# A change to a kernel

A Trainium2 kernel in Tile. Each change is traced through the code before it is run; then its result is given, and at the end why.

## The inputs

From the reference program:

~~~python
D_MODEL = 1024
BATCH = 1
SEQ = 256
DEPTH = 2
CHUNK = 64
N_MEM = 256
D_MIX = D_MODEL
D_GLA = D_MIX // 2
D_SGU = D_MIX - D_GLA
GLA_HEADS = 4
D_QK = D_GLA // 2
GLA_DK = D_QK // GLA_HEADS
GLA_DV = D_GLA // GLA_HEADS
GATE_RANK = 16
GATE_TEMP = 16.0
SGU_GROUPS = 4
SGU_BLOCK = 128
SGU_CH = D_SGU // SGU_GROUPS
XATTN_HEADS = 4
XATTN_DH = D_MODEL // XATTN_HEADS
N_EXPERTS = 16
N_EXPERT_GROUPS = 4
EXPERTS_PER_GROUP = N_EXPERTS // N_EXPERT_GROUPS
TOP_K = 2
D_EXPERT = D_MODEL // 2
DN_ALPHA = (2.0 * DEPTH) ** 0.25
DN_BETA = (8.0 * DEPTH) ** -0.25
LN_EPS = 1e-5
RMS_EPS = 1e-6
D_IN = 2 * D_QK + 2 * D_GLA + GATE_RANK + 2 * D_SGU
DEPTH_2 = 1
F32 = jnp.float32
EPS = 1e-6
PLE_DIM = 256
A_HEADS = 8
A_HEAD_DIM = 64
A_WIDTH = A_HEADS * A_HEAD_DIM
MOBA_BLOCK = 256
MOBA_TOPK = 3
MOBA_QCHUNK = 16
SSD_D_INNER = D_MODEL
SSD_HEAD_DIM = 64
SSD_HEADS = SSD_D_INNER // SSD_HEAD_DIM
SSD_GROUPS = 2
SSD_D_STATE = 128
SSD_CONV = 4
SSD_CHUNK = 256
MOE_GROUPS = 4
OFF_Q = 0
def setup_inputs(seed=0):
    out = dict(first_inputs(seed))
    for name, value in second_inputs(seed + 1).items():
        if name != "x":
            out[name + "_2"] = value
    return out
def setup_inputs(seed=0):
    import zlib
    import numpy as np
    out = dict(_drawn_inputs(seed))
    spreads = {}
    factors = {'d_skip_2': 5.133,
     'ssd_norm_g_2': 3.056,
     'ffn_norm_g_2': 2.682,
     'b_rg_2': 4.382,
     'b_re_2': 8.0,
     'final_norm_g_2': 2.857}
    for name, (base, spread) in spreads.items():
        noise = np.random.default_rng([zlib.crc32(name.encode()), seed]).standard_normal(out[name].shape)
        drawn = base * np.exp(spread * noise) if base else spread * noise
        out[name] = jnp.asarray(drawn.astype(out[name].dtype))
    for name, factor in factors.items():
        out[name] = (out[name] * factor).astype(out[name].dtype)
    return out
~~~

## The kernel

This version passes the check below. Parts that the changes do not touch are left out, as marked.

~~~python
from contextlib import nullcontext
import concourse.bass as bass
import concourse.tile as tile
from concourse import mybir
F32 = mybir.dt.float32
F32R = mybir.dt.float32r
I32 = mybir.dt.int32
BF16 = mybir.dt.bfloat16
AF = mybir.ActivationFunctionType
OP = mybir.AluOpType
AX = mybir.AxisListType
PSUM = bass.MemoryType.PSUM
T = 256
D = 1024
KT = D // 128
NE = 16
CAP = 64
ALPHA = 4.0 ** 0.25
NEG = -1.0e30
class Net:
    def __init__(self, tc, aps, cap=CAP, fallback=True, layers=2, bufs=(7, 6, 9, 2), flex=(1, 2, 2), late=2,
                 hp=("ln", "xm"), ao=1, plat=7, an=((0, 4), (0, 5), 0)):
        self.hp = hp
        self.ao = ao
        self.plat = plat
        self.an = an
        self.late = late
        self.flex = flex
        self.early = {}
        self.ready = {}
        self.due = []
        self.bufs = bufs
        self.layers = layers
        self.tc, self.nc, self.a = tc, tc.nc, aps
        self.cap = cap
        self.fallback = fallback
    def t8(self, name, shape=None, dtype=F32):
        return self.sb.tile(shape or [128, 2, 1024], dtype, tag="t8", name=name, bufs=self.NT8)
    def s2(self, name, shape, dtype=F32):
        return self.sb.tile(shape, dtype, tag="s2", name=name, bufs=6)
    def sm(self, name, shape, dtype=F32, bufs=2):
        return self.sb.tile(shape, dtype, tag=name, name=name, bufs=bufs)
    def const(self, name, shape, dtype=F32):
        return self.sb.tile(shape, dtype, tag="c_" + name, name=name, bufs=1)
    def acc(self, shape, name="acc"):
        return self.ps.tile(shape, F32, tag="y", name=name, bufs=4)
    def rp(self, shape, name="rp"):
        return self.ps.tile(shape, F32, tag="r", name=name, bufs=4)
    def mm(self, out, l, r, start, stop):
        return self.nc.tensor.matmul(out, lhsT=l, rhs=r, start=start, stop=stop, skip_group_check=True)
    def pin(self, ins):
        self.tc.keep_in_program_order(ins)
        return ins
    def mmp(self, *a):
        return self.pin(self.mm(*a))
    def flip(self, out, a):
        return self.pin(self.nc.tensor.transpose(out, a, self.ident))
    def tt(self, out, a, b, op):
        return self.nc.vector.tensor_tensor(out, a, b, op=op)
    def mul(self, out, a, b):
        return self.tt(out, a, b, OP.mult)
    def add(self, out, a, b):
        self.tt(out, a, b, OP.add)
    def stt(self, out, a, s, b, op0, op1, **k):
        return self.nc.vector.scalar_tensor_tensor(out, a, s, b, op0=op0, op1=op1, **k)
    def ts(self, out, a, s1, s2, op0, op1=None):
        if op1 is None:
            return self.nc.vector.tensor_scalar(out, a, s1, None, op0=op0)
        return self.nc.vector.tensor_scalar(out, a, s1, s2, op0=op0, op1=op1)
    def act(self, out, a, f, **k):
        return self.nc.scalar.activation(out, a, f, **k)
    def cp(self, out, a):
        return self.nc.scalar.activation(out, a, AF.Copy)
    def rsqrt(self, out, v, eps, scale=1.0, near=False):
        n = v.shape[-1]
        (self.nc.vector if near else self.nc.gpsimd).tensor_scalar(out, v, scale, eps, op0=OP.mult, op1=OP.add)
        self.nc.gpsimd.tensor_tensor(out, out, self.mhalf[:, :n], op=OP.pow)
    def bcast(self, ap1, n):
        return bass.AP(tensor=ap1.tensor, offset=ap1.offset, ap=[[0, 128], [1, n]])
    def setup(self):
        nc = self.nc
        self.ident = self.const("ident", [128, 128])
        self.mhalf = self.const("mhalf", [128, 16])
        d = self.jp = self.s2("jp", [128, 128])
        nc.gpsimd.iota(d, pattern=[[1, 128]], base=0, channel_multiplier=-1,
                       allow_small_or_imprecise_dtypes=True)
        self.ts(self.ident, d, 0.0, None, OP.is_equal)
        nc.vector.memset(self.mhalf, -0.5)
    def setup1(self):
        nc, d = self.nc, self.jp
        self.upinc = self.const("upinc", [128, 128])
        self.ones = self.const("ones", [128, 128])
        self.later = self.const("later", [128, 128])
        self.half = self.const("half", [128, 2])
        self.iot = self.const("iot", [128, CAP])
        self.slot = self.const("slot", [128, 1])
        self.tri4 = self.const("tri4", [128, 4, 4])
        nc.vector.memset(self.ones, 1.0)
        self.upb = self.const("upb", [128, 128], BF16)
        self.ts(self.upb, d, 0.0, None, OP.is_gt)
        self.oneb = self.const("oneb", [128, 128], BF16)
        nc.vector.memset(self.oneb, 1.0)
        self.ts(self.upinc, d, 0.0, None, OP.is_ge)
        self.ts(self.later, d, 0.0, 1.0 / 16.0, OP.is_lt, OP.mult)
        nc.vector.memset(self.later[64:128, 0:64], 0.0)
        nc.vector.memset(self.half, 0.0)
        nc.vector.memset(self.half[0:64, 0:1], 1.0 / 16.0)
        nc.vector.memset(self.half[64:128, 1:2], 1.0 / 16.0)
        self.side = self.const("side", [128, 2])
        self.ts(self.side, self.half, 16.0, None, OP.mult)
        self.i2 = self.const("i2", [128, 64])
        self.add(self.i2, self.ident[:, 0:64], self.ident[:, 64:128])
        nc.gpsimd.iota(self.iot, pattern=[[1, CAP]], base=1, channel_multiplier=0,
                       allow_small_or_imprecise_dtypes=True)
        if self.cap < CAP:
            nc.vector.memset(self.iot[:, self.cap:], -1.0)
        scr = self.s2("scr", [128, 128])
        self.stt(scr[:, 0:64], self.i2, 1.0, self.iot, OP.mult, OP.mult, accum_out=self.slot)
        e = self.s2("e4", [128, 4, 4])
        nc.gpsimd.iota(e, pattern=[[-1, 4], [1, 4]], base=0, channel_multiplier=0,
                       allow_small_or_imprecise_dtypes=True)
        self.ts(self.tri4, e, 0.0, -1.0e-37, OP.is_lt, OP.mult)
    def load(self, W, k0, segs, nk=4):
        n = sum(s[1] for s in segs)
        raw = self.sb.tile([128, nk, n], F32, tag="raw", name="raw", bufs=self.NRAW)
        o = 0
        for c0, w in segs:
            self.tc.keep_in_program_order(self.nc.sync.dma_start(
                raw[:, :, o:o + w], W[k0 * 128:(k0 + nk) * 128, c0:c0 + w].rearrange("(k p) f -> p k f", p=128)))
            o += w
        return raw
    def piece(self, W, k0, segs, nk=4):
# ... lines 133 to 135 left out
        raw = self.early.pop(key, None)
# ... lines 137 to 141 left out
        for j in range(0, nk, gr):
            hl = self.sb.tile([128, 2, gr, n], F32R, tag="hl", name="whl", bufs=self.NHL)
# ... lines 144 to 146 left out
    def ahead(self, split, items):
        for i, (W, k0, segs, nk) in enumerate(items):
            key = W.tensor.name, W.offset, k0, segs[0][0]
            if i < split:
                self.ready[key] = self.piece(W, k0, segs, nk)
            else:
                self.early[key] = self.load(W, k0, segs, nk)
    def preload(self, i, Wg, Wu, Wd):
        r, t = self.NRAW, self.flex[i]
        self.rooms = ["raw"] * 2 + ["t8"] + ["raw"] * 4 + ["t8"] + ["raw"] * (r - 6) + ["hl"] * self.NHL + ["t8"] * (1 + t)
        self.round = ["raw"] * 3 + ["vec"] + ["raw"] * (r - 3) + ["hl"] * self.NHL + ["t8"] * t
        self.loaded = 0
        todo = [(w, e, h) for p in range(2) for w in (0, 1) for h in range(2) for e in (2 * p, 2 * p + 1)]
        todo += [(2, e, h) for h in range(2) for e in range(2)]
        self.experts = {}
        for key in todo[:len(self.rooms)]:
            self.experts[key] = self.expert_load((Wg, Wu, Wd), *key)
    def expert_load(self, W, w, e, h):
        i = self.loaded
        room = self.rooms[i] if i < len(self.rooms) else self.round[(i - len(self.rooms)) % len(self.round)]
        self.loaded += 1
        k, f = (8, 512) if w < 2 else (4, 1024)
        n = {"raw": self.NRAW, "hl": self.NHL, "t8": self.NT8, "vec": 1}[room]
        raw = self.sb.tile([128, k // 2, f], F32, tag=room, name="we", bufs=n)
        self.tc.keep_in_program_order(self.nc.sync.dma_start(
            raw, W[w][e].rearrange("(p k) f -> p k f", k=k)[:, h * (k // 2):(h + 1) * (k // 2), :]))
        return raw
    def expert(self, W, w, e, h):
        key = w, e, h
        return self.experts.pop(key) if key in self.experts else self.expert_load(W, w, e, h)
    def split(self, hi, lo, src):
        self.cp(hi, src)
        return self.tt(lo, src, hi.bitcast(F32), OP.subtract)
    def urgent(self, what):
        return self.tc.high_priority() if what in self.hp else nullcontext()
    def after(self, ins):
        return self.tc.issue_after(ins) if ins else nullcontext()
    def proj(self, x, W, segs, tok=(), feat=(), kt=KT):
        xh, xl = x
        A = {(tt, i): self.acc([128, n]) for i, (c, n) in enumerate(tok) for tt in range(2)}
        Fp = [self.acc([128, 2, T], "facc") for _ in range((len(feat) + 1) // 2)]
        nk = min(kt, 4 if sum(s[1] for s in segs) <= 512 else 2)
        for kh in range(kt // nk):
            w = self.piece(W, kh * nk, segs, nk)
            for tt in range(2):
                for j in range(nk):
                    kk = kh * nk + j
                    f, l = kk == 0, kk == kt - 1
                    sh, sl = xh[:, kk, tt * 128:(tt + 1) * 128], xl[:, kk, tt * 128:(tt + 1) * 128]
                    hi, lo = w[j]
                    for i, (c, n) in enumerate(tok):
                        self.mm(A[tt, i], sh, hi[:, c:c + n], f, False)
                        self.mm(A[tt, i], sh, lo[:, c:c + n], False, False)
                    for i, (c, n) in enumerate(tok):
                        self.mm(A[tt, i], sl, hi[:, c:c + n], False, l)
            for b, c in enumerate(feat):
                for j in range(nk):
                    kk = kh * nk + j
                    hi, lo = w[j]
                    o = Fp[b // 2][:, b % 2, :]
                    self.mm(o, hi[:, c:c + 128], xh[:, kk, :], kk == 0 and b % 2 == 0, False)
                    self.mm(o, hi[:, c:c + 128], xl[:, kk, :], False, False)
                    self.mm(o, lo[:, c:c + 128], xh[:, kk, :], False, kk == kt - 1)
        return A, Fp
    def transpose_split(self, src, kt=KT, name="xT"):
        r = self.t8(name + "h", [128, kt, T], F32R), self.t8(name + "l", [128, kt, T], F32R)
        with self.urgent("ts"):
            for c in range(kt // 4):
                for tt in range(2):
                    self.turn(r, src, tt, c)
        return r
    def vec(self, aps):
        v = self.sb.tile([128, 2, D], F32, tag="vec", name="vec", bufs=1)
        for i, a in enumerate(aps):
            n = 1
            for s in a.shape:
                n *= s
            self.nc.gpsimd.dma_start(v[:, i, :n], self.bcast(a, n))
        return v
    def layer_norm(self, x, l, i, at_once=False):
        nc = self.nc
        v = self.vec([self.a["ln_g"][l, i], self.a["ln_b"][l, i]])
        r = self.t8("xTh", [128, KT, T], F32R), self.t8("xTl", [128, KT, T], F32R)
        gb = self.cols[:, 0, i], self.cols[:, 1, i]
        tmp = {}
        def part(tt, c, A):
            with self.urgent("ln"):
                return steps(tt, c, A)
        def steps(tt, c, A):
            o = [x[:, tt, i * 512:(i + 1) * 512] for i in range(2)]
            if c == 0:
                tmp[tt] = self.sm("st", [128, 2, 6])
            st = tmp[tt]
            with self.after(tmp.get("first")):
                if at_once:
                    self.stt(o[c], o[c], ALPHA, A, OP.mult, OP.add, accum_out=st[:, 0, c:c + 1])
                else:
                    self.stt(o[c], o[c], ALPHA, A, OP.mult, OP.add)
                    nc.vector.bn_stats(st[:, c, :], o[c])
            if c == 0:
                return
            mv = self.sm("mv", [128, 2])
            rs = self.sm("rs", [128, 1])
            if at_once:
                self.ts(mv[:, 0:1], st[:, 0, 0:1], st[:, 0, 1:2], -1.0 / D, OP.add, OP.mult)
                tmp["first"] = self.ts(mv[:, 1:2], mv[:, 0:1], 0.03125, None, OP.mult).ins
                ss = self.sm("ss", [128, 1])
                self.act(r[1][:, :, tt * 128:(tt + 1) * 128], x[:, tt, :].rearrange("p (a b) -> p a b", a=KT), AF.Square,
                         scale=0.03125, bias=mv[:, 1:2], accum_out=ss)
                self.rsqrt(rs, ss, 1e-5, near=True)
            else:
                nc.vector.bn_aggr(mv, st)
                self.rsqrt(rs, mv[:, 1:2], 1e-5, near=True)
            for c in range(2):
                self.ts(o[c], o[c], mv[:, 0:1], rs, OP.add if at_once else OP.subtract, OP.mult)
                self.turn(r, x, tt, c, gb)
            def rest():
                self.mul(x[:, tt, :], x[:, tt, :], v[:, 0, :])
                self.add(x[:, tt, :], x[:, tt, :], v[:, 1, :])
            self.due.append(rest)
        return part, r
    def before_moe(self, x, rw, v, mean, keep, got):
        nc = self.nc
        w, G, B, n = rw
        xs = [self.t8(i, None, F32R) for i in ("xsh", "xsl")]
        lg = self.sm("lg", [128, 40], bufs=1)[:, :2 * n].rearrange("p (t n) -> p t n", t=2)
        mv, q, st, rs, nr = {}, {}, {}, {}, {}
        def views(tt):
            z = x[:, tt, :] if mean else keep[:, tt, :]
            return [z] + [z.rearrange("p (j k) -> p k j", k=KT)] + \
                [i[:, tt, :].rearrange("p (k j) -> p k j", k=KT) for i in xs]
        def normal(tt):
            z = views(tt)[0]
            if mean:
                self.act(z, x[:, tt, :], AF.Identity, scale=rs[tt], bias=nr[tt])
            else:
                self.act(z, x[:, tt, :], AF.Copy, scale=rs[tt])
        def high(tt):
            _, z, h, _ = views(tt)
            return self.cp(h, z).ins
        def low(tt):
            _, z, h, o = views(tt)
            self.tt(o, z, h.bitcast(F32), OP.subtract)
        def finish(tt):
            self.mul(x[:, tt, :], x[:, tt, :], v[:, 0, :])
            self.add(x[:, tt, :], x[:, tt, :], v[:, 1, :])
        def part(tt, c, A):
            with self.urgent("bm"):
                return steps(tt, c, A)
        def steps(tt, c, A):
            o = x[:, tt, c * 512:(c + 1) * 512]
            if c == 0:
                st[tt] = self.sm("st", [128, 2, 6])
                q[tt] = self.acc([128, n], "q")
            if mean:
                self.stt(o, o, ALPHA, A, OP.mult, OP.add)
            else:
                self.stt(o, A, 0.5, o, OP.mult, OP.add)
            z = self.s2("zT", [128, 4, 128])
            p = self.rp([128, 4, 128], "trp")
            for j in range(4):
                kk = 4 * c + j
                nc.tensor.transpose(p[:, j, :], x[:, tt, kk * 128:(kk + 1) * 128], self.ident)
            self.cp(z, p)
            if mean:
                nc.vector.bn_stats(st[tt][:, c, :], o)
            for j in range(4):
                kk = 4 * c + j
                turned = self.mm(q[tt], z[:, j, :], w[:, kk, :], kk == 0, kk == KT - 1).ins
            if c == 0:
                if tt:
                    normal(0)
                    high(0)
                    low(0)
                return
            rs[tt] = self.sm("rs", [128, 1])
            if mean:
                mv[tt] = self.sm("mv", [128, 2])
                nc.vector.bn_aggr(mv[tt], st[tt])
                self.rsqrt(rs[tt], mv[tt][:, 1:2], 1e-5, near=True)
            else:
                ss = self.sm("ss", [128, 1])
                self.act(xs[1][:, tt, :], x[:, tt, :], AF.Square, scale=0.03125, accum_out=ss)
                self.rsqrt(rs[tt], ss, 1e-6, near=True)
            p = q[tt]
            if mean:
                g = self.sm("lgt", [128, n])
                self.stt(g, G, mv[tt][:, 0:1], p, OP.mult, OP.add)
                p = g
                nr[tt] = self.sm("nr", [128, 1])
                self.stt(nr[tt], mv[tt][:, 0:1], -1.0, rs[tt], OP.mult, OP.mult)
            self.stt(lg[:, tt, :], p, rs[tt], B, OP.mult, OP.add)
            if tt == 0:
                return turned
            normal(1)
        def second(exp):
            with self.after(exp):
                h = high(1)
            if exp:
                with self.after(h):
                    self.warm()
        got.extend((lg, xs, (second, lambda: low(1)), (lambda: [finish(t) for t in range(2)]) if mean else None))
        return part
    def gain_cols(self, g, b=None):
        c = self.sm("gc", [128, 2, KT], bufs=1)
        for i, a in enumerate((g, b)):
            if a is not None:
                self.nc.gpsimd.dma_start(c[:, i, :], a.rearrange("(p k) -> p k", k=KT))
        return c[:, 0], c[:, 1] if b is not None else None
    def norm_cols(self, l):
        r = self.s2("lnr", [48, 128])
        for i, n in enumerate(("ln_g", "ln_b")):
            self.nc.gpsimd.dma_start(r[24 * i:24 * i + 24], self.a[n][l].rearrange("n (k p) -> (n k) p", p=128))
        p = self.rp([128, 48], "lnp")
        self.nc.tensor.transpose(p, r, self.ident[0:48, 0:48])
        c = self.sm("lnc", [128, 2, 3, KT], bufs=1)
        self.cp(c, p.rearrange("p (a n k) -> p a n k", a=2, n=3))
        return c
    def turn(self, r, x, tt, c, gb=None):
        p = self.rp([128, 4, 128], "trp")
        for j in range(4):
            kk = 4 * c + j
            last = self.nc.tensor.transpose(p[:, j, :], x[:, tt, kk * 128:(kk + 1) * 128], self.ident)
        o = [t[:, 4 * c:4 * c + 4, tt * 128:(tt + 1) * 128] for t in r]
        if gb:
            t = self.s2("t32", [128, 4, 128])
            for j in range(4):
                g, b = (v[:, 4 * c + j:4 * c + j + 1] for v in gb)
                if j % 2:
                    self.ts(t[:, j, :], p[:, j, :], g, b, OP.mult, OP.add)
                else:
                    self.act(t[:, j, :], p[:, j, :], AF.Identity, scale=g, bias=b)
            self.anchor = self.split(o[0], o[1], t).ins
        elif len(o) == 2:
            self.split(o[0], o[1], p)
        else:
            return last.ins, self.cp(o[0], p).ins
    def rms_norm(self, x, g, out, v=None, tts=(0, 1)):
        if v is None:
            v = self.vec([g])
        for tt in tts:
            ss = self.sm("ss", [128, 1])
            o = out[:, tt, :]
            self.act(o, x[:, tt, :], AF.Square, accum_out=ss)
            rs = self.sm("rs", [128, 1])
            self.rsqrt(rs, ss, 1e-6, 1.0 / D)
            self.stt(o, x[:, tt, :], rs, v[:, 0, :], OP.mult, OP.mult)
        return out
    def proj_full(self, x, W, done, meanwhile=None):
        A = {(tt, c): self.acc([128, 512]) for tt in range(2) for c in range(2)}
        last, early = [None] * 5, None
        for k0 in (0, 4):
# ... lines 399 to 401 left out
            for i in range(4):
                tt, c = (i // 2, i % 2) if k0 else (i % 2, i // 2)
                for j, (hi, lo) in enumerate(w[c]):
                    kk, s = k0 + j, slice(tt * 128, (tt + 1) * 128)
                    with self.after(last[i] if kk >= KT - self.late else None):
                        self.mm(A[tt, c], x[0][:, kk, s], hi, kk == 0, False)
                        self.mm(A[tt, c], x[0][:, kk, s], lo, False, False)
                        m = self.mm(A[tt, c], x[1][:, kk, s], hi, False, kk == KT - 1)
                if k0:
                    last[i + 1] = m.ins
# ... lines 412 to 416 left out
    def flush(self):
        for f in self.due:
            with self.tc.issue_after(self.anchor):
                f()
        self.due = []
    def mixer1(self, xT, l, mid=None):
        nc, a = self.nc, self.a
        W = a["w_in"][l]
# ... lines 425 to 428 left out
        v2 = self.sb.tile([128, 4, 512], F32, tag="vec", name="v2", bufs=1)
# ... lines 430 to 440 left out
        for tt in range(2):
# ... lines 442 to 445 left out
        for tt in range(2):
# ... lines 447 to 449 left out
        for tt in range(2):
# ... lines 451 to 459 left out
        for tt in range(2):
# ... lines 461 to 470 left out
        A, _ = self.proj(xT, W, [(512, 512)], tok=[(0, 512)])
        vr = self.t8("vr")
        for tt in range(2):
            self.cp(vr[:, tt, 0:512], A[tt, 0])
        self.flush()
        A, _ = self.proj(xT, W, [(1024, 512)], tok=[(0, 512)])
        for tt in range(2):
# ... lines 478 to 481 left out
        for i, c0 in enumerate((2064, 1552)):
            A, _ = self.proj(xT, W, [(c0, 512)], tok=[(0, 512)])
# ... lines 484 to 500 left out
        S = self.sb.tile([128, 2, 2, 128], F32, tag="m", name="S", bufs=1)
# ... lines 502 to 534 left out
        wsT = self.sb.tile([128, 4, 128], F32, tag="m", name="wsT", bufs=1)
# ... lines 536 to 540 left out
        for tt in range(2):
# ... lines 542 to 548 left out
    def mem_load(self):
        mem = self.t8("mem")
        self.nc.gpsimd.dma_start(mem, self.a["mem"][0].rearrange("(t p) d -> p t d", p=128))
        return mem
    def mem_T(self, mem=None):
        if mem is None:
            mem = self.t8("mem")
            self.nc.sync.dma_start(mem, self.a["mem"][0].rearrange("(t p) d -> p t d", p=128))
        return self.transpose_split(mem, name="mT")
    def mem_k(self, mT, l):
        kT = self.t8("kT", [128, 8, T])
        def step(c):
            _, Fp = self.proj(mT, self.a["wk_x"][l], [(c * 512, 512)], feat=[0, 128, 256, 384])
            for i in range(2):
                self.cp(kT[:, 4 * c + 2 * i:4 * c + 2 * i + 2, :], Fp[i])
        return kT, step
    def mem_v(self, mT, l):
        v = self.t8("v")
        def step(c):
            A, _ = self.proj(mT, self.a["wv_x"][l], [(c * 512, 512)], tok=[(0, 512)])
            for tt in range(2):
                self.cp(v[:, tt, c * 512:(c + 1) * 512], A[tt, 0])
        return v, step
    def xattn(self, xT, kv, l, after, meanwhile):
# ... lines 573 to 577 left out
        def query(c):
            _, Fp = self.proj(xT, a["wq_x"][l], [(c * 512, 512)], feat=[0, 128, 256, 384])
            with self.urgent("xq"):
                for i in range(2):
                    self.cp(qT[:, 4 * c + 2 * i:4 * c + 2 * i + 2, :], Fp[i])
        def scores(h):
            with self.urgent("xs"):
                ps = self.rp([128, 2, T], "sc")
                for tt in range(2):
# ... lines 587 to 627 left out
    def router_weights(self, parts, name=None):
        nc = self.nc
        n = sum(p[0].shape[-1] for p in parts)
        w = self.const(name, [128, KT, n]) if name else self.s2("rw", [128, KT, n])
        bias = self.sm("rb%d" % n, [128, n], bufs=1)
        o = 0
        for wp, bp in parts:
            k = wp.shape[-1]
            nc.gpsimd.dma_start(w[:, :, o:o + k], wp.rearrange("(k p) f -> p k f", p=128))
            nc.gpsimd.dma_start(bias[:, o:o + k], self.bcast(bp, k))
            o += k
        return w, bias, n
    def fold(self, rw, g, b=None):
        nc = self.nc
        w, bias, n = rw
        gw = self.sm("gw", [128, KT, 20], bufs=1)[:, :, :n]
        self.mul(gw, w, g[:, :, None].to_broadcast([128, KT, n]))
        if b is None:
            return gw, None, bias, n
        bw = self.s2("bw", [128, KT, n])
        self.mul(bw, w, b[:, :, None].to_broadcast([128, KT, n]))
        p = self.rp([128, 2, n], "gwp")
        for i, t in enumerate((gw, bw)):
            for kk in range(KT):
                self.mm(p[:, i, :], self.ones, t[:, kk, :], kk == 0 and i == 0, kk == KT - 1)
        c = self.sm("gwc", [128, 2, n], bufs=1)
        self.ts(c[:, 0, :], p[:, 0, :], -1.0, None, OP.mult)
        self.add(c[:, 1, :], p[:, 1, :], bias)
        return gw, c[:, 0, :], c[:, 1, :], n
    def rank4(self, v, g, name):
        me = v[:, :, :, None].to_broadcast([128, g, 4, 4])
        ot = v[:, :, None, :].to_broadcast([128, g, 4, 4])
        d, c = self.s2("rkd", [128, g, 4, 4]), self.s2("rkc", [128, g, 4, 4], BF16)
        self.tt(d, ot, me, OP.subtract)
        self.tt(c, d, self.tri4[:, None, :, :].to_broadcast([128, g, 4, 4]), OP.is_gt)
        r = self.sm(name, [128, g, 4], bufs=1)
        self.nc.vector.tensor_reduce(r, c, axis=AX.X, op=OP.add)
        return r
    def best(self, v, e):
        g, n = v.shape[1:]
        m = self.sm("bmx", [128, 16])[:, :g]
        self.nc.vector.tensor_reduce(m, v, axis=AX.X, op=OP.max)
        self.tt(e, v, m[:, :, None].to_broadcast([128, g, n]), OP.subtract)
        return self.act(e, e, AF.Exp).ins
    def warm(self):
        self.act(self.sm("warm", [128, 1], bufs=1), self.mhalf[:, 0:1], AF.Silu)
    def route1(self, lg):
        e = self.sm("re", [128, 40], bufs=1)[:, :32].rearrange("p (t n) -> p t n", t=2)
        exp = self.best(lg, e)
        e8 = e.rearrange("p t (g e) -> p (t g) e", e=4)
        rk = self.rank4(lg.rearrange("p t (g e) -> p (t g) e", e=4), 8, "rk")
        m = self.sm("m8", [128, 8, 4], bufs=1)
        self.stt(m, rk, 2.0, e8, OP.is_lt, OP.mult)
        gsc = self.sm("gsc", [128, 2, 4])
        self.nc.vector.tensor_reduce(gsc.rearrange("p t g -> p (t g)"), m, axis=AX.X, op=OP.add)
        gr = self.rank4(gsc, 2, "gr")
        gs = self.sm("gsel", [128, 2, 4])
        self.ts(gs, gr, 0.0, None, OP.is_equal)
        g8 = gs.rearrange("p t g -> p (t g)")[:, :, None].to_broadcast([128, 8, 4])
        sel = self.sm("sel", [128, 2, 16], BF16)
        self.stt(sel.rearrange("p t (g e) -> p (t g) e", e=4), rk, 2.0, g8, OP.is_lt, OP.mult)
        def weights():
            gate = self.sm("gate", [128, 2, 16], bufs=1)
            self.mul(gate, sel, e)
            den = self.sm("den", [128, 2])
            self.nc.vector.tensor_reduce(den, gate, axis=AX.X, op=OP.add)
            self.nc.vector.reciprocal(den, den)
            self.mul(gate, gate, den[:, :, None].to_broadcast([128, 2, 16]))
            return gate
        return sel, weights, exp
    def route2(self, lg):
        v = lg.rearrange("p t (g e) -> p (t g) e", e=4)
        rk = self.rank4(v, 10, "rk2").rearrange("p (t g) e -> p t g e", t=2)
        gs = self.sm("gsel", [128, 2, 4])
        self.ts(gs, rk[:, :, 0, :], 0.0, None, OP.is_equal)
        sel = self.sm("sel", [128, 2, 16], BF16)
        for tt in range(2):
            self.stt(sel[:, tt, :].rearrange("p (g e) -> p g e", e=4), rk[:, tt, 1:5, :], 2.0,
                     gs[:, tt, :, None].to_broadcast([128, 4, 4]), OP.is_lt, OP.mult)
        def weights():
            e = self.sm("re", [128, 40], bufs=1).rearrange("p (t n) -> p t n", t=2)
            with self.after(self.best(v, e.rearrange("p t (g e) -> p (t g) e", e=4))):
                self.warm()
            pw = self.sm("pw", [128, 2])
            self.nc.vector.tensor_reduce(pw, e[:, :, 0:4], axis=AX.X, op=OP.add)
            gate = self.sm("gate", [128, 2, 16], bufs=1)
            self.mul(gate, sel, e[:, :, 4:20])
            den = self.sm("den", [128, 2])
            self.nc.vector.tensor_reduce(den, gate, axis=AX.X, op=OP.add)
            self.mul(den, den, pw)
            self.nc.vector.reciprocal(den, den)
            self.mul(gate, gate, den[:, :, None].to_broadcast([128, 2, 16]))
            return gate
        return sel, weights, None
    def moe(self, lg, xs, second, finish, gc, route, Wg, Wu, Wd, fill, source):
        nc = self.nc
        gain, offset = gc
        W = Wg, Wu, Wd
        with self.urgent("rt"):
            sel, weights, exp = route(lg)
        second[0](exp)
        pp = self.rp([128, 2, 16], "pp")
        self.mm(pp[:, 0, :], self.upb, sel[:, 0, :], True, True)
        self.mm(pp[:, 1, :], self.oneb, sel[:, 0, :], True, False)
        self.mm(pp[:, 1, :], self.upb, sel[:, 1, :], False, True)
        pos = self.sm("pos", [128, 2, 16], bufs=1)
        self.stt(pos, pp, 1.0, sel, OP.add, OP.mult)
        Dm = self.t8("Dm", [128, 2, 16, 64], F32R)
        def slots(e, n, tts=slice(0, 2)):
            m = tts.stop - tts.start
            return self.tt(Dm[:, tts, e:e + n, :], self.iot[:, None, None, :].to_broadcast([128, m, n, 64]),
                    pos[:, tts, e:e + n, None].to_broadcast([128, m, n, 64]), OP.is_equal)
        XG = {}
        def gather(e, ks):
            if e >= NE:
                return
            if e not in XG:
                XG[e] = self.t8("XG", [128, KT, 4, 64])
            with self.urgent("ga"):
                ps = {k: self.rp([128, 2, 4, 64], "gath") for k in ks}
                for i in range(2):
                    for k, p in ps.items():
                        for kk in (k, k + 1):
                            for tt in range(2):
                                self.mmp(p[:, kk - k], xs[i][:, tt, kk * 128:(kk + 1) * 128], Dm[:, tt, e:e + 4, :],
                                         tt == 0 and i == 0 and kk == k, tt == 1 and i == 1)
                for k, p in ps.items():
                    for kk in (k, k + 1):
                        o, g = XG[e][:, kk], gain[:, kk:kk + 1]
                        b = None if offset is None else offset[:, kk:kk + 1]
                        if kk % 2:
                            last = self.ts(o, p[:, kk - k], g, b, OP.mult, None if b is None else OP.add)
                        else:
                            self.act(o, p[:, kk - k], AF.Copy if b is None else AF.Identity, scale=g,
                                     **({} if b is None else {"bias": b}))
            return last
        slots(0, 4, slice(0, 1))
        first = slots(0, 4, slice(1, 2)).ins
        with self.after(first):
            second[1]()
        last = gather(0, (0, 2, 4, 6))
        with self.after(first):
            for e in (4, 8, 12):
                slots(e, 4)
        gate = weights()
        if finish:
            with self.after(last.ins):
                finish()
        over = None
        if self.fallback:
            pp = self.rp([128, 16], "cnt")
            for tt in range(2):
                self.mm(pp, self.oneb, sel[:, tt, :], tt == 0, tt == 1)
            cm = self.sm("cm", [128, 1])
            nc.vector.tensor_reduce(cm, pp, axis=AX.X, op=OP.max)
            flag = self.sm("flag", [128, 1], I32)
            go = self.sm("go", [128, 2, 16], bufs=1)
            self.stt(go, pos, float(self.cap), gate, OP.is_gt, OP.mult)
            over = (flag, go)
        fill("head")
        gsl = self.sm("gsl", [128, 8])
        Y = {(tt, c): self.acc([128, 512], "ysum") for tt in range(2) for c in range(2)}
        def slot_gates():
            gp = self.sm("gparts", [128, 2, 8, 2, 2], F32R, bufs=1)
            g2 = gate.rearrange("p t (e i) -> p t e i", i=2)
            self.split(gp[:, :, :, 0, :], gp[:, :, :, 1, :], g2)
            pg = self.rp([128, 8, 2, 2], "pg")
            for e in range(8):
                for tt in range(2):
                    self.mmp(pg[:, e], Dm[:, tt, 2 * e:2 * e + 2, :].rearrange("p e s -> p (e s)"),
                             gp[:, tt, e].rearrange("p i j -> p (i j)"), tt == 0, tt == 1)
            gd = self.sm("gd", [128, 8, 2])
            nc.vector.tensor_reduce(gd, pg.rearrange("p e i j -> p e j i"), axis=AX.X, op=OP.add)
            self.mul(gd, gd, self.side[:, None, :].to_broadcast([128, 8, 2]))
            nc.vector.tensor_reduce(gsl, gd, axis=AX.X, op=OP.add)
        def up(i, w):
            p = self.rp([128, 512], "gu")
            g = XG[i // 2 * 4]
            for h in range(2):
                ws = [self.expert(W, w, 2 * i + s, h) for s in range(2)]
                for j in range(4):
                    kk = 4 * h + j
                    for s in range(2):
                        self.mmp(p[64 * s:64 * s + 64], g[:, kk, 2 * (i % 2) + s, :], ws[s][:, j, :],
                                 kk == 0, kk == KT - 1)
            return p
        H, DT, PS = {}, {}, {}
        def middle(pg, pu):
            t = self.t8("mid", [128, 3, 512])
            sg, h = t[:, 0], t[:, 1].rearrange("p (j q) -> p j q", j=4)
            self.act(sg, pg, AF.Silu)
            self.mul(h.rearrange("p j q -> p q j"), sg.rearrange("p (q j) -> p q j", j=4),
                     pu.rearrange("p (q j) -> p q j", j=4))
            return h, t[:, 2].rearrange("p (j q) -> p j q", j=4)
        def turned(i, h):
            pt = self.rp([128, 4, 128], "gut")
            for j in range(4):
                self.flip(pt[:, j, :], h[0][:, j, :])
            H[i] = h[1]
            self.cp(H[i], pt)
        def rows(i):
            with self.urgent("rows"):
                p = self.rp([128, 2, T], "dtp")
                for s in range(2):
                    for tt in range(2):
                        self.flip(p[:, s, tt * 128:(tt + 1) * 128],
                                  pos[:, tt, 2 * i + s:2 * i + s + 1].to_broadcast([128, 128]))
                DT[i] = self.s2("DT", [128, T], F32R)
                for s in range(2):
                    h = slice(64 * s, 64 * s + 64)
                    self.ts(DT[i][h], p[h, s], self.slot[h], None, OP.is_equal)
        def down(i, apart=False):
            h = H.pop(i)
            ps = [self.rp([128, 512], "dn") for _ in range(2)]
            ws = {(s, jh): self.expert(W, 2, 2 * i + s, jh) for jh in range(2) for s in range(2)}
            todo = [(f, c) for c in range(2) for f in range(4)] if apart else \
                [(f, c) for f in range(4) for c in range(2)]
            for f, c in todo:
                for s in range(2):
                    self.mmp(ps[c][64 * s:64 * s + 64], h[:, f, 64 * s:64 * s + 64],
                             ws[s, f // 2][:, f % 2, c * 512:(c + 1) * 512], f == 0, f == 3)
            PS[i] = []
            with self.urgent("dn"):
                room = self.t8("dd", [128, 2, 2, 512], F32R) if apart else None
                for c, p in enumerate(ps):
                    dh, dl = (room[:, c, 0], room[:, c, 1]) if apart else \
                        (self.s2(n, [128, 512], F32R) for n in ("dh", "dl"))
                    self.act(dh, p, AF.Copy, scale=gsl[:, i:i + 1])
                    self.stt(dl, p, gsl[:, i:i + 1], dh.bitcast(F32), OP.mult, OP.subtract)
                    PS[i].append((dh, dl))
        def spread(i):
            for c, parts in enumerate(PS.pop(i)):
                for tt in range(2):
                    for j, d in enumerate(parts):
                        self.mmp(Y[tt, c], DT[i][:, tt * 128:(tt + 1) * 128], d, i == 0 and j == 0,
                                 i == NE // 2 - 1 and j == 1)
        last = NE // 2 - 1
        for i in range(NE // 2):
# ... lines 866 to 876 left out
            if i == last and over:
                self.tc.keep_in_program_order(
                    nc.vector.tensor_scalar(flag, cm, float(self.cap), None, op0=OP.is_gt))
            rows(i)
            fill(i)
# ... lines 882 to 888 left out
    def overflow(self, over, Y, source, Wg, Wu, Wd):
# ... lines 890 to 894 left out
        with tc.If(rv > 0):
            xt = source() if callable(source) else source
            xT = self.t8("fxT", [128, KT, T])
            for k2 in range(KT // 2):
                p = self.rp([128, 2, T], "ftp")
                for j in range(2):
# ... lines 901 to 906 left out
            with tc.For_i(0, NE) as e:
# ... lines 908 to 910 left out
                for i, W in enumerate((Wg, Wu)):
                    A = [self.rp([128, 512], "facc") for _ in range(2)]
                    for kk in range(KT):
                        w, turn = room[:, turn % 4, :], turn + 1
                        nc.sync.dma_start(w, W[bass.ds(e, 1), kk * 128:(kk + 1) * 128, :].rearrange(
                            "o p f -> p (o f)"))
                        for tt in range(2):
                            self.mm(A[tt], xT[:, kk, tt * 128:(tt + 1) * 128], w, kk == 0, kk == KT - 1)
                    for tt in range(2):
                        self.act(h[:, i, tt, :], A[tt], AF.Copy if i else AF.Silu)
# ... lines 921 to 938 left out
    def setup2(self):
# ... lines 940 to 949 left out
        gb = self.cols[:, :, 2, :]
        self.mul(gb, gb, p[:, None, 68:76].to_broadcast([128, 2, KT]))
        self.hv = self.const("hv", [128, 3, 16])
        for i, n in enumerate(("dt_bias_2", "a_log_2", "d_skip_2")):
            nc.gpsimd.dma_start(self.hv[:, i, :], self.bcast(a[n][0], 16))
        self.act(self.hv[:, 1, :], self.hv[:, 1, :], AF.Exp)
        self.dist = dist = self.sb.tile([128, 384], F32, tag="m", name="dist", bufs=1)
# ... lines 957 to 981 left out
        def mix(h, e):
            with self.urgent("am"):
                pt = self.rp([128, 3, 128], "apt")
                for i in range(3):
                    nc.tensor.transpose(pt[:, i, :], e[:, i * 128:(i + 1) * 128], self.ident)
                pT = self.s2("apT", [128, 3, 128])
                self.cp(pT, pt)
                self.mm(po[0][:, h, :], pT[:, 0, :], v[:, 0, h * 64:(h + 1) * 64], True, True)
                self.mm(po[1][:, h, :], pT[:, 1, :], v[:, 0, h * 64:(h + 1) * 64], True, False)
                self.mm(po[1][:, h, :], pT[:, 2, :], v[:, 1, h * 64:(h + 1) * 64], False, True)
        e = [scores(0), scores(1)]
        def steps(hs):
            if not po:
                po.extend(self.acc([128, 8, 64], "po") for _ in range(2))
            for h in hs:
                mix(h, e.pop(0))
                if h < 6:
                    e.append(scores(h + 2))
        def finish():
            with self.urgent("af"):
                nc.vector.reciprocal(sm, sm)
                o = self.t8("ao", [128, 2, 512])
                for tt in range(2):
                    self.mul(o[:, tt, :].rearrange("p (h d) -> p h d", h=8), po[tt],
                             sm[:, tt, :, None].to_broadcast([128, 8, 64]))
            return self.transpose_split(o, kt=4, name="oT")
        return steps, finish
    def ssd(self, xs, bc, zs, dt):
# ... lines 1010 to 1030 left out
        Y = []
        def heads(h0, n):
# ... lines 1033 to 1035 left out
            for h in range(h0, h0 + n):
# ... lines 1037 to 1041 left out
                with self.urgent("se"):
# ... lines 1043 to 1051 left out
                    self.stt(e[:, 256:384], e[:, 256:384], dt[:, 1, h:h + 1], cb[c][:, 256:384], OP.mult, OP.mult)
                x0, x1 = (xs[:, i, h * 64:(h + 1) * 64] for i in range(2))
                with self.urgent("sy"):
                    self.mm(Y[0][:, h % 8, :], e[:, 0:128], x0, True, True)
# ... lines 1056 to 1059 left out
            for tt in range(2):
                o = u[:, tt, c * 512:(c + 1) * 512]
                self.mul(o.rearrange("p (h d) -> p h d", h=8),
                         xs[:, tt, c * 512:(c + 1) * 512].rearrange("p (h d) -> p h d", h=8),
                         self.hv[:, 2, 8 * c:8 * c + 8, None].to_broadcast([128, 8, 64]))
                self.add(o, o, Y[tt].rearrange("p h d -> p (h d)"))
# ... lines 1066 to 1073 left out
    def mixer2(self, x, hT, after, meanwhile):
        nc, a = self.nc, self.a
        W = a["w_in_2"][0]
        A, _ = self.proj(hT, W, [(1024, 512)], tok=[(0, 512)])
# ... lines 1078 to 1083 left out
        for tt in range(2):
# ... lines 1085 to 1089 left out
        for tt in range(2):
# ... lines 1091 to 1094 left out
        for tt in range(2):
# ... lines 1096 to 1126 left out
        A, _ = self.proj(hT, W, [(1536, 512), (4096, 16)], tok=[(0, 512), (512, 16)])
        dt = self.sm("dt", [128, 2, 16], bufs=1)
        dn = self.s2("dn", [128, 2, 16])
        for tt in range(2):
            self.stt(dt[:, tt, :], A[tt, 1], rs[tt], self.hv[:, 0, :], OP.mult, OP.add)
            self.act(zs[:, tt, 0:512], A[tt, 0], AF.Silu, scale=rs[tt])
        xs = self.t8("xs")
        for k2 in range(4):
            for tt in range(2):
                p = self.rp([128, 2, 128], "xsp")
                for j in range(2):
                    nc.tensor.transpose(p[:, j, :], xc[:, 2 * k2 + j, tt * 128:(tt + 1) * 128], self.ident)
                nc.vector.tensor_copy(xs[:, tt, k2 * 256:(k2 + 1) * 256], p.rearrange("p a b -> p (a b)"))
        self.stt(dn, dt, -1.0, dt, OP.mult, OP.min)
        self.act(dn, dn, AF.Exp)
        self.act(dn, dn, AF.Ln, bias=1.0)
        self.stt(dt, dt, 0.0, dn, OP.max, OP.add)
        A, _ = self.proj(hT, W, [(2048, 512)], tok=[(0, 512)])
        for tt in range(2):
# ... lines 1146 to 1148 left out
        def gates(g, c0, c):
            A, _ = self.proj(hT, W, [(c0 + c * 512, 512)], tok=[(0, 512)])
            for tt in range(2):
                self.act(g[:, tt, c * 512:(c + 1) * 512], A[tt, 0], AF.Tanh, scale=half[tt])
        u, heads = self.ssd(xs, bc, zs, dt)
        todo = [(ga, 4112, 0), (ga, 4112, 1), (gb, 5136, 0), (gb, 5136, 1)]
        for w in [0, -1, 4, -1, 8, -1, 12, -1]:
# ... lines 1156 to 1159 left out
        for c in range(2):
            A, _ = self.proj(oT, a["w_out_a_2"][0], [(c * 512, 512)], tok=[(0, 512)], kt=4)
# ... lines 1162 to 1165 left out
        for c in range(2):
            A, _ = self.proj(uT, a["w_out_b_2"][0], [(c * 512, 512)], tok=[(0, 512)])
# ... lines 1168 to 1173 left out
    def ple_load(self):
        o = self.t8("ple")
        self.nc.gpsimd.dma_start(o[:, 0, 0:512].rearrange("p (t d) -> p t d", t=2),
                                 self.a["p_2"][0, 0].rearrange("(t p) d -> p t d", p=128))
        return o
    def ple_turn(self, o):
        pt = o[:, 0, 0:512].rearrange("p (t d) -> p t d", t=2)
        t = self.t8("pT", [128, 2, 2, T], F32R)
        hi, lo = t[:, 0], t[:, 1]
        p = self.rp([128, 2, T], "ptp")
        for j in range(2):
            for tt in range(2):
                self.nc.tensor.transpose(p[:, j, tt * 128:(tt + 1) * 128], pt[:, tt, j * 128:(j + 1) * 128], self.ident)
        self.split(hi, lo, p)
        return hi, lo
    def ple_proj(self, hi, lo, o):
        for c in range(2):
            w = self.piece(self.a["w_ple_proj_2"][0], 0, [(c * 512, 512)], 2)
            ps = [self.rp([128, 512], "plp") for _ in range(2)]
            for tt, p in enumerate(ps):
                for kk, (h, l) in enumerate(w):
                    s = slice(tt * 128, (tt + 1) * 128)
                    self.mm(p, hi[:, kk, s], h, kk == 0, False)
                    self.mm(p, hi[:, kk, s], l, False, False)
                    self.mm(p, lo[:, kk, s], h, False, kk == 1)
            for tt, p in enumerate(ps):
                self.cp(o[:, tt, c * 512:(c + 1) * 512], p)
    def tail(self, x, Y, ple):
        a = self.a
        v = self.vec([a["final_norm_g_2"]])
        xT = self.t8("xTh", [128, KT, T], F32R), self.t8("xTl", [128, KT, T], F32R)
        for tt in range(2):
            for c in range(2):
# ... lines 1207 to 1210 left out
        def part(tt, c, A):
            g = self.s2("pg8", [128, 512])
            s = slice(c * 512, (c + 1) * 512)
            self.act(g, A, AF.Sigmoid)
            self.mul(ple[:, tt, s], ple[:, tt, s], g)
            self.add(ple[:, tt, s], ple[:, tt, s], x[:, tt, s])
            if c:
                self.rms_norm(ple, None, out, v, (tt,))
        self.proj_full(xT, a["w_ple_gate_2"][0], part)
        return out
    def run(self, out, upto=None):
        tc = self.tc
        self.NRAW, self.NHL, self.NT8, self.GR = self.bufs
        with tc.tile_pool(name="sb", bufs=1) as self.sb, \
                tc.tile_pool(name="ps", bufs=1, space=PSUM) as self.ps:
            r = self.body(upto)
            o = out[0].rearrange("(t p) d -> p t d", p=128)
            for tt in range(2):
                self.nc.sync.dma_start(o[:, tt, :], r[:, tt, :])
    def body(self, upto):
        nc, a = self.nc, self.a
        x = self.const("x", [128, 2, D])
        for tt in range(2):
# ... lines 1234 to 1238 left out
        for l in range(self.layers):
            def mid():
                nonlocal mT
                mT = self.mem_T()
# ... lines 1243 to 1256 left out
            yT = self.transpose_split(y, name="yT")
            if l + 1 == self.layers:
                self.setup2()
            part, xT0 = self.layer_norm(x, l, 0)
# ... lines 1261 to 1271 left out
            def after():
                return self.before_moe(x, rw, v_, True, None, got)
# ... lines 1274 to 1276 left out
            def fill(where):
                nonlocal k, v, vs
                if where == "next":
                    if l + 1 < self.layers:
                        W, V = a["w_in"][l + 1], a["wv_x"][1]
                        items = [(V, 0, [(0, 512)], 4), (V, 4, [(0, 512)], 4)]
                        self.ahead(self.an[0][0], (items + [(W, k0, [(0, 512), (1536, 16)], 2) for k0 in (0, 2, 4, 6)])[:self.an[0][1]])
                    else:
                        W = a["w_in_2"][0]
# ... lines 1286 to 1297 left out
            Y = self.moe(*got, gc, self.route1, a["w_gate"][l], a["w_up"][l], a["w_down"][l], fill, x)
# ... lines 1299 to 1307 left out
        def after():
            rw = self.router_weights([(a["w_rg_2"][0], a["b_rg_2"][0]), (a["w_re_2"][0], a["b_re_2"][0])])
            rw = self.fold(rw, self.cw[:, 60:68])
            v = None
            self.gc = self.gain_cols(a["ffn_norm_g_2"][0])
            return self.before_moe(x, rw, v, False, self.t8("h2"), got)
# ... lines 1314 to 1316 left out
        def hidden():
            return self.rms_norm(x, a["ffn_norm_g_2"][0], self.t8("h2"))
        ple = None
        def fill(where):
            nonlocal ple
            if where == 5:
                ple = self.ple_load()
            if where == 6:
                ple = self.ple_turn(ple) + (ple,)
            if where == self.plat:
                self.ple_proj(*ple)
            if where == "next":
                self.ahead(self.an[2], [(a["w_ple_gate_2"][0], k0, [(c0, 512)], 4) for k0 in (0, 4) for c0 in (0, 512)])
        Y = self.moe(*got, self.gc, self.route2, a["w_gate_2"][0], a["w_up_2"][0], a["w_down_2"][0], fill, hidden)
        return self.tail(x, Y, ple[2])
_INS = ['x', 'mem', 'w_in', 'w_a2', 'b_a', 'gla_norm_g', 'w_s', 'b_s', 'sgu_ln_g', 'sgu_ln_b', 'w_out',
# ... lines 1333 to 1336 left out
def kernel(**inputs):
# ... lines 1338 to 1342 left out
    nc = _bacc.Bacc("TRN2", target_bir_lowering=False, num_devices=1, dynamic_dma_scratch_size=8192)
    arrays, aps = {}, {}
    for name in _INS:
        a = _np.ascontiguousarray(inputs[name])
        arrays[f"in_{name}_dram"] = a
        aps[name] = nc.dram_tensor(f"in_{name}_dram", a.shape, _mybir.dt.from_np(a.dtype),
                                   kind="ExternalInput").ap()
    out = nc.dram_tensor("out_0_dram", (1, T, D), F32, kind="ExternalOutput").ap()
    with _tile.TileContext(nc, schedule_with_timeline_sim=True) as tc:
        Net(tc, aps).run(out)
    r = _run(nc, [arrays], core_ids=[0])
    return r.results[0]["out_0_dram"]
~~~

## The check

Each version is built for the chip and then run in the instruction-level simulator with its race detector on. The run must end, and the outputs must be finite and agree with the reference within bounds. A version can fail by a data race, a semaphore race, a deadlock, NaN or inf, wrong values, a read of memory that it has not written, or a refusal by the build. The simulator fills memory that was never written with NaN and refuses most reads of bytes that still belong to an earlier tile. Tile gives a tile its slot at its first write; tiles of one tag take their slots in the order in which the code first writes them, while other ready work may be reordered; a deadlock over slots is found when the kernel is built.

## Change 1, to the kernel above

~~~diff
--- before.py
+++ after.py
@@ -18,7 +18,7 @@
 ALPHA = 4.0 ** 0.25
 NEG = -1.0e30
 class Net:
-    def __init__(self, tc, aps, cap=CAP, fallback=True, layers=2, bufs=(7, 6, 9, 2), flex=(1, 2, 2), late=2,
+    def __init__(self, tc, aps, cap=CAP, fallback=True, layers=2, bufs=(7, 6, 9, 2), flex=(1, 3, 1), late=2,
                  hp=("ln", "xm"), ao=1, plat=7, an=((0, 4), (0, 5), 0)):
         self.hp = hp
         self.ao = ao
~~~

### Trace

1. The diff has one hunk. The default `flex=(1, 2, 2)` becomes `flex=(1, 3, 1)`. `preload` reads it as `t = self.flex[i]`, which sets the number of expert tiles of tag `t8` in `self.rooms` and `self.round`. Tag `t8` has NT8 = 9 slots, and `bufs` stays (7, 6, 9, 2). Shapes, PSUM tags and explicit semaphores are untouched.

2. `rooms` with r = 7 is raw×2, t8, raw×4, t8, raw×1, hl×6, then t8×(1+t). The fixed part is 2+1+4+1+1+6 = 15 entries.
 - i = 0: t = 1, 17 loads, four in t8, unchanged.
 - i = 1: t goes 2 → 3, 18 → 19 loads, five → six in t8.
 - i = 2: t goes 2 → 1, 18 → 17 loads, five → four in t8.
 `todo` holds 16 + 4 = 20 keys, so the slice `todo[:len(self.rooms)]` stays within it.

3. Which experts sit in t8 at i = 1? Indices 0..7 are the p = 0 keys. Index 2 is (0,0,1) and index 7 is (1,1,1). Index 15 is (1,3,1), 16 is (2,0,0), 17 is (2,1,0), and the new 18 is (2,0,1). The first two are read by `up(0, w)`, (1,3,1) by `up(1, 1)`, and the last three by `down(0)`. None is read before an `up`.

4. Size: an expert tile is [128, 4, 512] or [128, 2, 1024] F32, which is 8192 bytes per partition. That equals the t8 default [128, 2, 1024]. SBUF therefore does not grow, and the build has no space reason to refuse. The DMA form for (2,0,1) is the one already used for (2,0,0), with h = 1 selecting k rows 2:4.

5. What else holds t8 when the layer-1 MoE begins? `before_moe` makes `xsh` and `xsl`. With `mean` True it writes z in x, a const, so it has no keep tile. `moe` makes `Dm` by `self.t8("Dm", ...)`, and `gather(0, (0, 2, 4, 6))` makes `XG[0]`. `Dm` and the xs pair stay live until the last gather (e = 12), and `Dm` also serves `slot_gates`.
 Before: 5 + xsh + xsl + Dm + XG = 9, exactly the slots.
 After: 6 + 2 + 1 + 1 = 10.

6. Can one of the other nine be released before XG is first written? The six expert tiles are read only by `up` and `down`. `up` has `g = XG[i // 2 * 4]` as stationary operand, so it needs XG written; `down(0)` needs H from `up(0)`. The xs tiles wait for gathers 4, 8 and 12, whose XG tiles come later in the same tag. `Dm` waits for the same gathers. Every holder depends on XG, and XG waits for a holder. That is a cycle over slots.

7. Does this depend on where `preload(1, ...)` stands? Its call is in left-out lines of `body`. If it precedes the first gather, the cycle of step 6 holds whatever its order against xs. If it came only in `fill("head")`, XG[0] would already hold a slot. The tenth tile, (2,0,1), would then wait for `up(0)` to release (0,0,1). The second `fill` is printed whole and handles neither "head" nor a preload, and the printed part of `moe` has no preload call and no index i to pass. For i = 2 the call thus appears to stand before `moe`. The same placement for l = 1 is likely, though unprinted.

8. Does i = 2 support that count? There `keep` is `self.t8("h2")`. At the old t = 2 it gives 5 + h2 + xsh + xsl + Dm = 9. `second[1]()` performs `low(1)`, the last read of h2, and XG then takes its slot. That fits exactly with an early preload. With t = 1 the peak is 8, so this side loosens.

9. Is the shorter round at i = 2 harmful? `round` is raw×3, vec, raw×4, hl×6, t8×1, and layer 0 has the same list. Key-to-tile mapping goes through `self.experts` and `expert_load`, so a different room does not change which weights are read. `ple_load` at `where == 5` takes a t8 slot under less pressure. No fault appears here.

10. Could a race or stale read come first? Tile orders releases and accesses for these tiles, and the new tile is wholly written by its DMA before its reads. A slot shortage shows at build time, before any value exists.

11. Weighing: i = 2 and layer 0 look sound. In layer 1 the sixth preloaded t8 tile raises demand before the first `up` from 9 to 10 of 9 slots, and each holder depends on XG. The forecast is a slot deadlock found by the build; the remaining doubt is the unprinted place of the preload call.

Verdict before the run: it deadlocks (chance of passing: 14 in 100).

### Result

The version deadlocked.

~~~text
DeadlockException: Deadlock detected!
Tile gc_8535 (needed by I-8536, InstDMACopy from kernel.py::354) is waiting for a slot of tag 'gc' (without tag= or offset=, a tile's tag is its name) of pool 'sb' (bufs=1); all of that tag's slots are held by gc_4622.
Tile we_5490 (needed by I-5491, InstDMACopy from kernel.py::171) is waiting for a slot of tag 'raw' of pool 'sb' (bufs=7); all of that tag's slots are held by we_5067, we_5069, we_5073, we_5075, we_5077, we_5079, we_5083.
Tile XG_5271 (needed by I-5308, InstActivation from kernel.py::71) is waiting for a slot of tag 't8' of pool 'sb' (bufs=9); all of that tag's slots are held by Dm_5267, we_5071, we_5081, we_5097, we_5099, we_5101, we_5103, xsh_4980, xsl_4981.
Tile cnt_5329 (needed by I-5330, InstMatmult from kernel.py::50) is waiting for a slot of tag 'r' of pool 'ps' (bufs=4); all of that tag's slots are held by gath_5272, gath_5273, gath_5274, gath_5275.
If the tiles on a line above must be live at the same time, raise bufs= for their tag or give some of them another tag.
  line 1351, in kernel: with _tile.TileContext(nc, schedule_with_timeline_sim=True) as tc:
~~~

## Why change 1 failed

Another version passed the same check. Against the failing version:

~~~diff
--- before.py
+++ after.py
@@ -18,7 +18,7 @@
 ALPHA = 4.0 ** 0.25
 NEG = -1.0e30
 class Net:
-    def __init__(self, tc, aps, cap=CAP, fallback=True, layers=2, bufs=(7, 6, 9, 2), flex=(1, 3, 1), late=2,
+    def __init__(self, tc, aps, cap=CAP, fallback=True, layers=2, bufs=(7, 6, 9, 2), flex=(1, 2, 2), late=2,
                  hp=("ln", "xm"), ao=1, plat=7, an=((0, 4), (0, 5), 0)):
         self.hp = hp
         self.ao = ao
@@ -273,8 +273,7 @@
         mv, q, st, rs, nr = {}, {}, {}, {}, {}
         def views(tt):
             z = x[:, tt, :] if mean else keep[:, tt, :]
-            return [z] + [z.rearrange("p (j k) -> p k j", k=KT)] + \
-                [i[:, tt, :].rearrange("p (k j) -> p k j", k=KT) for i in xs]
+            return [z, z] + [i[:, tt, :] for i in xs]
         def normal(tt):
             z = views(tt)[0]
             if mean:
@@ -749,7 +748,7 @@
                     for k, p in ps.items():
                         for kk in (k, k + 1):
                             for tt in range(2):
-                                self.mmp(p[:, kk - k], xs[i][:, tt, kk * 128:(kk + 1) * 128], Dm[:, tt, e:e + 4, :],
+                                self.mmp(p[:, kk - k], xs[i][:, tt, :].rearrange("p (j k) -> p k j", k=KT)[:, kk], Dm[:, tt, e:e + 4, :],
                                          tt == 0 and i == 0 and kk == k, tt == 1 and i == 1)
                 for k, p in ps.items():
                     for kk in (k, k + 1):
~~~

The deciding rule is stated by the message and follows from the code: tag `t8` has `bufs=9`, and a tile waits until one of its slots is released.

In the second MoE layer (i = 1), `t = self.flex[i]` is 3. `rooms` then puts six expert tiles in `t8`: load indices 2, 7, 15, 16, 17 and 18. The message lists exactly six (we_5071, we_5081, we_5097, we_5099, we_5101, we_5103) plus xsh_4980, xsl_4981 and Dm_5267, which makes nine.

`XG[e] = self.t8("XG", [128, KT, 4, 64])` needs a tenth. Its first write is the copy out of `gath`, I-5308. Releasing an expert tile needs `up` or `down`; `up` reads `g = XG[i // 2 * 4]` and `down(0)` follows from it. The xs pair and `Dm` wait for the later gathers, whose XG tiles come after this one. No holder can leave.

The other lines are consequences: four `gath` tiles hold all of tag `r`, so `cnt` waits, and the seven `raw` tiles hold up the next weight load. `gc_8535` likely queues behind the same stall through gc_4622.

Hunk 1 restores `flex=(1, 2, 2)`. That gives five expert tiles, so XG takes the ninth slot. It removes the shortage and does not merely silence the check.

On a chip. The build stops while the instructions are being ordered, so no program exists and nothing reaches a chip.

The trace in hindsight. The forecast was right, and by the real cause. Steps 5 and 6 decided it: "After: 6 + 2 + 1 + 1 = 10" against nine slots, with every holder depending on XG. Recounted, the room indices, the keys in step 3 and the nine holders agree with the message. 

Step 7 rested on an unprinted call. The result settles it: all six expert tiles held `t8` slots before XG was first written, so the preload stood before the first gather. Step 8's use of i = 2 as support was an inference that this result fits but does not itself test. The looser i = 2 setting, `flex[2] = 1`, was never reached and is not run; the trace named no second fault.

To carry over. When a change raises how many prefetched tiles share a tag with working tiles, count all tiles live at the first write of the one that the prefetched tiles' readers need (here XG), and compare that with `bufs`. A change that is neutral in bytes can still exceed the slots.
